# A change to a kernel

A Trainium2 kernel in Tile for eight cores. Each change is traced through the code before it is run; then its result is given, and at the end why.

## The inputs

From the reference program:

~~~python
D_MODEL = 1024
BATCH = 1
SEQ = 256
DEPTH = 1
N_HEADS = 8
HEAD_DIM = 64
ATTN_WIDTH = N_HEADS * HEAD_DIM
MOBA_BLOCK = 256
MOBA_TOPK = 3
Q_CHUNK = 64
NUM_BUCKETS = 32
MAX_DISTANCE = 128
POOL_WINDOWS = (2, 4, 8, 16)
POOL_GROUPS = 4
POOL_GROUP_DIM = 128
POOL_WIDTH = POOL_GROUPS * POOL_GROUP_DIM
N_BRANCHES = 2
IN_COLS = 3 * ATTN_WIDTH + POOL_WIDTH + N_BRANCHES * D_MODEL
N_EXPERTS = 32
TOP_K = 4
D_EXPERT = D_MODEL
SWIGLU_LIMIT = 7.0
SWIGLU_ALPHA = 1.702
EXPERT_BLOCK = 128
PLE_DIM = 256
RMS_EPS = 1e-6
kernel_name = "hybrid_moba_pool_moe_block"
_drawn_inputs = setup_float32
def setup_float32(seed: int = 0) -> dict:
    key = jax.random.key(0)
    ks = jax.random.split(key, 24)
    def nrm(k, shape, scale):
        return jax.random.normal(k, shape, jnp.float32) * scale
    D, E, F = D_MODEL, N_EXPERTS, D_EXPERT
    return {
        "x": nrm(ks[0], (BATCH, SEQ, D), 1.0),
        "p": nrm(ks[1], (DEPTH, BATCH, SEQ, PLE_DIM), 1.0),
        "rel_bias": nrm(ks[2], (NUM_BUCKETS, N_HEADS), 0.5),
        "norm_mix_g": 1.0 + nrm(ks[3], (DEPTH, D), 0.05),
        "w_in": nrm(ks[4], (DEPTH, D, IN_COLS), D ** -0.5),
        "pool_w": nrm(ks[5], (DEPTH, POOL_GROUPS, POOL_GROUP_DIM, POOL_GROUP_DIM), POOL_GROUP_DIM ** -0.5),
        "pool_scale": 1.0 + nrm(ks[6], (DEPTH, POOL_WIDTH), 0.1),
        "w_o_attn": nrm(ks[7], (DEPTH, ATTN_WIDTH, D), ATTN_WIDTH ** -0.5),
        "w_o_pool": nrm(ks[8], (DEPTH, POOL_WIDTH, D), POOL_WIDTH ** -0.5),
        "w_out": nrm(ks[9], (DEPTH, D, D), D ** -0.5),
        "norm_ffn_g": 1.0 + nrm(ks[10], (DEPTH, D), 0.05),
        "router_w": nrm(ks[11], (DEPTH, D, E), D ** -0.5),
        "router_b": nrm(ks[12], (DEPTH, E), 0.01),
        "w_gate_up": nrm(ks[13], (DEPTH, E, D, 2 * F), D ** -0.5),
        "b_gate_up": nrm(ks[14], (DEPTH, E, 2 * F), 0.02),
        "w_down": nrm(ks[15], (DEPTH, E, F, D), F ** -0.5),
        "b_down": nrm(ks[16], (DEPTH, E, D), 0.02),
        "norm_ple_g": 1.0 + nrm(ks[17], (DEPTH, D), 0.05),
        "w_ple_gate": nrm(ks[18], (DEPTH, D, D), D ** -0.5),
        "w_ple_proj": nrm(ks[19], (DEPTH, PLE_DIM, D), PLE_DIM ** -0.5),
        "norm_final_g": 1.0 + nrm(ks[20], (D,), 0.05),
    }
def setup_float32(seed=0):
    import zlib
    import numpy as np
    out = dict(_drawn_inputs(seed))
    spreads = {}
    factors = {'router_b': 2.729, 'b_gate_up': 6.04, 'b_down': 6.945, 'norm_ple_g': 7.255}
    for name, (base, spread) in spreads.items():
        noise = np.random.default_rng([zlib.crc32(name.encode()), seed]).standard_normal(out[name].shape)
        drawn = base * np.exp(spread * noise) if base else spread * noise
        out[name] = __import__('jax').numpy.asarray(drawn.astype(out[name].dtype))
    for name, factor in factors.items():
        out[name] = (out[name] * factor).astype(out[name].dtype)
    return out
def setup_inputs():
    return {k: jnp.asarray(v).astype(jnp.bfloat16) for k, v in setup_float32(0).items()}
~~~

## The kernel

This version passes the check below.

~~~python
import numpy as np
import concourse.bass as bass
from concourse import mybir
F32 = mybir.dt.float32
BF = mybir.dt.bfloat16
H16 = mybir.dt.float16
ALU = mybir.AluOpType
ACT = mybir.ActivationFunctionType
AX = mybir.AxisListType
AXES = ("core_a", "core_b", "hbm")
GROUPS = [list(range(8))]
EPS = 1e-6
def input_shard_spec():
    return {
        "w_in": (None, None, AXES),
        "rel_bias": (None, AXES),
        "w_gate_up": (None, AXES, None, None),
        "b_gate_up": (None, AXES, None),
        "w_down": (None, AXES, None, None),
        "b_down": (None, AXES, None),
    }
def _bucket_onehot():
    n = np.arange(256)
    large = 16 + (np.log(np.maximum(n, 1).astype(np.float32) / 16) / np.log(8.0) * 16).astype(np.int32)
    bucket = np.where(n < 16, n, np.minimum(large, 31))
    oh = np.zeros((33, 512), np.float32)
    for j in range(255):
        oh[32, j] = 1.0
    for j in range(255, 511):
        oh[bucket[j - 255], j] = 1.0
    oh[32, 511] = 1.0
    return oh
def _pool_tables():
    tabs = np.zeros((8, 128, 3, 128), np.float32)
    for d in range(8):
        w = (2, 4, 8, 16)[d // 2]
        a = np.zeros((256, 256), np.float32)
        for t in range(256):
            a[t, max(0, t + 1 - w):t + 1] = 1.0 / min(t + 1, w)
            a[t, t] -= 1.0
        at = a.T
        tabs[d, :, 0] = at[0:128, 0:128]
        tabs[d, :, 1] = at[0:128, 128:256]
        tabs[d, :, 2] = at[128:256, 128:256]
    return tabs
def kernel(tc, ins, outs):
    with (
        tc.sbuf_pool(name="main", bufs=1) as sb,
        tc.sbuf_pool(name="wts", bufs=31) as wpool,
        tc.sbuf_pool(name="work", bufs=2) as work,
        tc.psum_pool(name="ps", bufs=8) as psum,
        tc.tile_pool(name="dr", bufs=1, space=bass.MemoryType.DRAM) as dram,
    ):
        with tc.manual_schedule(engines={mybir.EngineType.PE, mybir.EngineType.DVE, mybir.EngineType.Activation, mybir.EngineType.SP}):
            _body(tc, ins, outs, sb, wpool, work, psum, dram)
def _body(tc, ins, outs, sb, wpool, work, psum, dram):
    nc = tc.nc
    V, S, G, T, SP = nc.vector, nc.scalar, nc.gpsimd, nc.tensor, nc.sync
    import ml_dtypes
    bf16 = ml_dtypes.bfloat16
    id_dram = nc.inline_tensor(np.eye(128).astype(bf16), name="identity")
    oh_dram = nc.inline_tensor(_bucket_onehot().astype(bf16), name="bucket_onehot")
    pool_dram = nc.inline_tensor(_pool_tables().reshape(8 * 128, 384).astype(np.float16), name="pool_tables")
    def ps(shape, dt=F32):
        return psum.tile(shape, dt, tag="b", name="b")
    pid = nc.partition_id()
    idb = sb.tile([128, 128], BF, name="idb")
    S.dma_start(out=idb[:], in_=id_dram[:, :])
    xt = sb.tile([128, 2, 1024], BF, tag="t3", name="xt")
    xv = ins["x"][0].rearrange("(a p) c -> p a c", p=128)
    for a in range(2):
        SP.dma_start(out=xt[:, a, :], in_=xv[:, a, :])
    gv = sb.tile([28, 128], BF, name="gv")
    S.dma_start(out=gv[0:8, :], in_=ins["norm_mix_g"][0].rearrange("(k p) -> k p", p=128))
    S.dma_start(out=gv[8:16, :], in_=ins["norm_ple_g"][0].rearrange("(k p) -> k p", p=128))
    S.dma_start(out=gv[16:24, :], in_=ins["norm_ffn_g"][0].rearrange("(k p) -> k p", p=128))
    S.dma_start(out=gv[24:28, :], in_=ins["pool_scale"][0].rearrange("(k p) -> k p", p=128))
    rb = sb.tile([33, 1], BF, name="rb")
    V.memset(rb[32:33, :], -1.0e30)
    S.dma_start(out=rb[0:32, :], in_=ins["rel_bias"][:, :])
    S.preload_act_table_set("natural_log_exp_and_others")
    stream = []
    def bulk(out, in_):
        i = SP.dma_start(out=out, in_=in_)
        if len(stream) >= 3:
            tc.add_manual_dep(i.ins, stream[-3].ins.name, mybir.DependencyInfo(mybir.DependencyClass.Sync, mybir.DependencyReason.DATA), reason="limit bulk loads in flight")
        stream.append(i)
    oh = sb.tile([33, 512], BF, name="oh")
    SP.dma_start(out=oh[:], in_=oh_dram[:, :])
    wv = ins["w_in"][0].rearrange("(k p) c -> p k c", p=128)
    win = []
    for h in range(2):
        t = wpool.tile([128, 4, 512], BF, tag="w", name="w")
        for k in range(2):
            SP.dma_start(out=t[:, 2 * k:2 * k + 2, :], in_=wv[:, 4 * h + 2 * k:4 * h + 2 * k + 2, :])
        win.append(t)
    gu_w, dn_w = {}, {}
    def gu_pieces():
        for P in range(2):
            for n in range(4):
                for kh in range(2):
                    for e in range(2):
                        t = wpool.tile([128, 4, 512], BF, tag="w", name="w")
                        src = ins["w_gate_up"][0, 2 * P + e].rearrange("(k p) f -> p k f", p=128)
                        bulk(t[:], src[:, 4 * kh:4 * kh + 4, 512 * n:512 * n + 512])
                        gu_w[P, n, e, kh] = t
                        yield
    gu_it = gu_pieces()
    def more(n=1):
        for _ in range(n):
            next(gu_it)
    ones32 = sb.tile([128, 1], F32, name="ones32")
    V.memset(ones32[:], 1.0)
    oneb = sb.tile([128, 128], BF, name="oneb")
    V.memset(oneb[:], 1.0)
    epst = sb.tile([128, 1], F32, name="epst")
    V.memset(epst[:], EPS)
    upb = sb.tile([128, 128], BF, name="upb")
    G.affine_select(out=upb[:], in_=oneb[:], pattern=[[1, 128]], compare_op=ALU.is_gt, fill=0.0, base=0, channel_multiplier=-1)
    iota = sb.tile([128, 64], F32, name="iota")
    G.iota(iota[:], pattern=[[1, 64]], base=0, channel_multiplier=0, allow_small_or_imprecise_dtypes=True)
    id32 = sb.tile([128, 128], F32, name="id32")
    idh = sb.tile([128, 128], H16, name="idh")
    q32 = sb.tile([128, 4, 32], F32, name="q32")
    ea = sb.tile([128, 2, 32], BF, name="ea")
    sel = sb.tile([128, 8, 64], BF, name="sel")
    def rsqrt_mean(out, ssum, n):
        S.activation(out, ssum, ACT.Ln, bias=epst[0:n, :], scale=1.0 / 1024)
        S.activation(out, out, ACT.Exp, scale=-0.5)
    hankel_d = dram.tile([1, 512], BF, name="hankel_d")
    bvec = sb.tile([1, 512], BF, name="bvec")
    more()
    pt = sb.tile([128, 3, 128], H16, name="pt")
    SP.dma_start(out=pt[:].rearrange("p a b -> p (a b)"), in_=pool_dram[bass.ds(pid * 128, 128), :])
    more()
    tps = []
    for k2 in range(4):
        tp = ps([128, 2, 256], BF)
        for kk in range(2):
            for a in range(2):
                T.transpose(tp[:, kk, 128 * a:128 * a + 128], xt[:, a, 128 * (2 * k2 + kk):128 * (2 * k2 + kk) + 128], idb[:])
        tps.append(tp)
    gT = sb.tile([128, 28], F32, name="gT")
    gps = ps([128, 28], BF)
    T.transpose(gps[:], gv[:], idb[0:28, 0:28])
    V.tensor_copy(gT[:], gps[:])
    bps = ps([1, 512])
    T.matmul(bps[:], lhsT=rb[:], rhs=oh[:], start=True, stop=True)
    xT = sb.tile([128, 8, 256], H16, tag="t4", name="xT")
    for k2 in range(4):
        if k2 % 2 == 0:
            V.tensor_tensor(out=xT[:, 2 * k2:2 * k2 + 2, :], in0=tps[k2][:], in1=gT[:, 2 * k2:2 * k2 + 2].unsqueeze(2).to_broadcast([128, 2, 256]), op=ALU.mult)
        else:
            for kk in range(2):
                S.activation(xT[:, 2 * k2 + kk, :], tps[k2][:, kk, :], ACT.Copy, scale=gT[:, 2 * k2 + kk:2 * k2 + kk + 1])
    V.tensor_copy(bvec[:], bps[:])
    V.tensor_copy(idh[:], idb[:])
    V.tensor_copy(id32[:], idb[:])
    ssq = sb.tile([128, 2], F32, name="ssq")
    rst = sb.tile([128, 2], F32, name="rst")
    junk = sb.tile([128, 2, 1024], BF, tag="t1", name="junk")
    for a in range(2):
        S.activation(junk[:, a, :], xt[:, a, :], ACT.Square, accum_out=ssq[:, a:a + 1])
    rsqrt_mean(rst[:], ssq[:], 128)
    SP.dma_start(out=hankel_d[:, :], in_=bvec[:])
    more(2)
    hk = sb.tile([128, 2, 256], BF, name="hk")
    hd = hankel_d[:, :]
    SP.dma_start(out=hk[:], in_=bass.AP(hd.tensor, hd.offset, [[1, 128], [128, 2], [1, 256]]))
    more()
    woa = sb.tile([64, 8, 2, 64], BF, name="woa")
    wop = sb.tile([128, 4, 2, 64], BF, name="wop")
    for h in range(2):
        SP.dma_start(out=woa[:, :, h, :], in_=ins["w_o_attn"][0].rearrange("(k p) (h c) -> p k h c", p=64, h=2)[:, :, h, bass.ds(pid * 64, 64)])
        more()
        SP.dma_start(out=wop[:, :, h, :], in_=ins["w_o_pool"][0].rearrange("(k p) (h c) -> p k h c", p=128, h=2)[:, :, h, bass.ds(pid * 64, 64)])
        more()
    pw = sb.tile([128, 4, 2, 128], BF, name="pw")
    SP.dma_start(out=pw[64:128], in_=ins["pool_w"][0].rearrange("g (j p) d -> p g j d", p=64))
    more()
    wout = sb.tile([128, 1024], BF, name="wout")
    for h in range(2):
        SP.dma_start(out=wout[64 * h:64 * h + 64, :], in_=ins["w_out"][0, 512 * h:512 * h + 512, :][bass.ds(pid * 64, 64), :])
        more()
    xo = sb.tile([128, 256], BF, name="xo")
    pown = sb.tile([32, 256], BF, name="pown")
    pov = ins["p"][0, 0].rearrange("(a r) c -> a r c", a=2)
    for q in range(4):
        for a in range(2):
            SP.dma_start(out=xo[32 * q + 16 * a:32 * q + 16 * a + 16, :],
                         in_=ins["x"][0, 128 * a:128 * a + 128, 256 * q:256 * q + 256][bass.ds(pid * 16, 16), :])
        more()
    rw = sb.tile([128, 8, 32], BF, name="rw")
    SP.dma_start(out=rw[:], in_=ins["router_w"][0].rearrange("(k p) e -> p k e", p=128))
    gffn = sb.tile([128, 256], BF, name="gffn")
    gfin = sb.tile([128, 256], BF, name="gfin")
    gf = ins["norm_ffn_g"][0, :]
    SP.dma_start(out=gffn[:], in_=bass.AP(gf.tensor, gf.offset, [[256, 4], [0, 32], [1, 256]]))
    rbias = sb.tile([32, 32], BF, name="rbias")
    SP.dma_start(out=rbias[:], in_=ins["router_b"][0:1, :].to_broadcast([32, 32]))
    more()
    bgu = sb.tile([128, 2048], BF, name="bgu")
    G.memset(bgu[:], 0.0)
    SP.dma_start(out=bgu[0:4, :], in_=ins["b_gate_up"][0])
    SP.dma_start(out=bgu[4:8, 0:1024], in_=ins["b_down"][0])
    more()
    gf = ins["norm_final_g"][:]
    SP.dma_start(out=gfin[:], in_=bass.AP(gf.tensor, gf.offset, [[256, 4], [0, 32], [1, 256]]))
    for a in range(2):
        SP.dma_start(out=pown[16 * a:16 * a + 16, :], in_=pov[a][bass.ds(pid * 16, 16), :])
    for _ in gu_it:
        pass
    wproj = sb.tile([128, 2, 1024], BF, name="wproj")
    wpg = {}
    def load_wpg(i):
        wpg[i] = wpool.tile([128, 2, 1024], BF, tag="w", name="w")
        bulk(wpg[i][:], ins["w_ple_gate"][0].rearrange("(k p) f -> p k f", p=128)[:, 2 * i:2 * i + 2, :])
    for q in range(4):
        for P in range(2):
            for e in range(2):
                t = wpool.tile([128, 8, 256], BF, tag="w", name="w")
                src = ins["w_down"][0, 2 * P + e].rearrange("(k p) f -> p k f", p=128)
                last = (q, P, e) == (3, 1, 1)
                for ks in (slice(0, 4), slice(4, 8)) if last else (slice(0, 8),):
                    bulk(t[:, ks], src[:, ks, 256 * q:256 * q + 256])
                dn_w[q, P, e] = t
        if q == 2:
            load_wpg(0)
    for i in range(1, 4):
        load_wpg(i)
    for k in range(2):
        bulk(wproj[:, k, :], ins["w_ple_proj"][0][128 * k:128 * k + 128, :])
    pj = sb.tile([128, 2, 512], H16, tag="t5", name="pj")
    pps = [ps([128, 512]) for a in range(2)]
    for k in range(8):
        for a in range(2):
            T.matmul(pps[a][:], lhsT=xT[:, k, 128 * a:128 * a + 128], rhs=win[k // 4][:, k % 4, :], start=(k == 0), stop=(k == 7))
    S.activation(pj[:, 0, :], pps[0][:], ACT.Copy, scale=rst[:, 0:1])
    V.tensor_scalar(out=pj[:, 1, :], in0=pps[1][:], scalar1=rst[:, 1:2], scalar2=None, op0=ALU.mult)
    rc = sb.tile([128, 8, 2, 64], H16, name="rc")
    with tc.collective(replica_groups=GROUPS, shared_outs=[rc[:]], sems=1) as cc:
        (sem,) = cc.sems
        cc.remote_dma_broadcast_einops(rc[:], pj[:], remote_sem=sem, rearrange="R p a (S c) -> S p R a c")
        cc.wait_inc(sem, 16, acquire=[rc[:]])
    r32 = sb.tile([128, 32], F32, name="r32")
    V.tensor_reduce(out=r32[:], in_=idb[:].rearrange("p (r j) -> p j r", r=4), axis=AX.X, op=ALU.add)
    V.tensor_copy(q32[:], r32[:].unsqueeze(1).to_broadcast([128, 4, 32]))
    V.memset(ea[:], 0.0)
    r16 = sb.tile([128, 16], F32, name="r16")
    V.tensor_reduce(out=r16[:], in_=idb[:].rearrange("p (r j) -> p j r", r=8), axis=AX.X, op=ALU.add)
    for a in range(2):
        V.tensor_copy(ea[:, a, 16 * a:16 * a + 16], r16[:])
    V.tensor_copy(sel[:], idb[:, 0:8].unsqueeze(2).to_broadcast([128, 8, 64]))
    qk = sb.tile([64, 2, 256], H16, name="qk")
    qkp = ps([64, 2, 256], H16)
    for r in range(2):
        for a in range(2):
            T.transpose(qkp[:, r, 128 * a:128 * a + 128], rc[:, r, a, :], idh[:])
    V.tensor_copy(qk[:], qkp[:])
    sp_ = ps([128, 2, 256])
    for a in range(2):
        T.matmul(sp_[:, a, :], lhsT=qk[:, 0, 128 * a:128 * a + 128], rhs=qk[:, 1, :], start=True, stop=True)
    sc = sb.tile([128, 2, 256], F32, tag="t6", name="sc")
    V.scalar_tensor_tensor(out=sc[:], in0=sp_[:], scalar=0.125, in1=hk[:, :, ::-1], op0=ALU.mult, op1=ALU.add)
    mx = sb.tile([128, 2], F32, name="mx")
    V.tensor_reduce(out=mx[:], in_=sc[:], axis=AX.X, op=ALU.max, negate=True)
    pr = sb.tile([128, 2, 256], H16, name="pr")
    sm = sb.tile([128, 2], F32, name="sm")
    for a in range(2):
        S.activation(pr[:, a, :], sc[:, a, :], ACT.Exp, bias=mx[:, a:a + 1], accum_out=sm[:, a:a + 1])
    rs = sb.tile([128, 2], F32, name="rs")
    V.reciprocal(rs[:], sm[:])
    for a in range(2):
        V.tensor_scalar(out=pr[:, a, :], in0=pr[:, a, :], scalar1=rs[:, a:a + 1], scalar2=None, op0=ALU.mult)
    ptp = ps([128, 3, 128], H16)
    for i, (a, kt) in enumerate(((0, 0), (1, 0), (1, 1))):
        T.transpose(ptp[:, i, :], pr[:, a, 128 * kt:128 * kt + 128], idh[:])
    pT = sb.tile([128, 3, 128], H16, name="pT")
    V.tensor_copy(pT[:], ptp[:])
    ap_ = ps([128, 256])
    T.matmul(ap_[0:64, 0:128], lhsT=rc[:, 2, 0, :], rhs=pT[:, 0, :], start=True, stop=True)
    T.matmul(ap_[0:64, 128:256], lhsT=rc[:, 2, 0, :], rhs=pT[:, 1, :], start=True, stop=False)
    T.matmul(ap_[0:64, 128:256], lhsT=rc[:, 2, 1, :], rhs=pT[:, 2, :], start=False, stop=True)
    T.matmul(ap_[64:128, 0:128], lhsT=rc[:, 3, 0, :], rhs=pt[:, 0, :], start=True, stop=True)
    T.matmul(ap_[64:128, 128:256], lhsT=rc[:, 3, 0, :], rhs=pt[:, 1, :], start=True, stop=False)
    T.matmul(ap_[64:128, 128:256], lhsT=rc[:, 3, 1, :], rhs=pt[:, 2, :], start=False, stop=True)
    am = sb.tile([128, 256], H16, name="am")
    V.tensor_copy(am[:], ap_[:])
    ag = sb.tile([128, 8, 256], H16, tag="t1", name="ag")
    with tc.collective(replica_groups=GROUPS, shared_outs=[ag[:]], sems=1) as cc:
        (sem,) = cc.sems
        cc.remote_dma_broadcast_einops(ag[:], am[:], remote_sem=sem, repeat="R p f -> S p R f")
        cc.wait_inc(sem, 16, acquire=[ag[:]])
    sg = sb.tile([128, 2, 256], F32, tag="t7", name="sg")
    for b in range(2):
        gp = ps([128, 256], H16)
        for h in range(2):
            for a in range(2):
                T.transpose(gp[64 * h:64 * h + 64, 128 * a:128 * a + 128], rc[:, 4 + 2 * b + h, a, :], idh[:])
        S.activation(sg[:, b, :], gp[:], ACT.Exp, scale=-1.0)
    S.activation(sg[:], sg[:], ACT.Ln, bias=ones32[:, 0:1])
    S.activation(sg[:], sg[:], ACT.Exp, scale=-1.0)
    pl = sb.tile([128, 4, 256], H16, tag="t5", name="pl")
    for g2 in range(2):
        plp = ps([128, 2, 256])
        for gg in range(2):
            g = 2 * g2 + gg
            for j in range(2):
                T.matmul(plp[:, gg, :], lhsT=pw[64:128, g, j, :], rhs=ag[64:128, 2 * g + j, :], start=(j == 0), stop=(j == 1))
        V.tensor_tensor(out=pl[:, 2 * g2:2 * g2 + 2, :], in0=plp[:], in1=gT[:, 24 + 2 * g2:26 + 2 * g2].unsqueeze(2).to_broadcast([128, 2, 256]), op=ALU.mult)
    oa = ps([128, 256])
    for r in range(8):
        T.matmul(oa[:], lhsT=woa[:, r].rearrange("p h c -> p (h c)"), rhs=ag[0:64, r, :], start=(r == 0), stop=(r == 7))
    op = ps([128, 256])
    for g in range(4):
        T.matmul(op[:], lhsT=wop[:, g].rearrange("p h c -> p (h c)"), rhs=pl[:, g, :], start=(g == 0), stop=(g == 3))
    m0 = sb.tile([128, 256], F32, name="m0")
    V.tensor_tensor(out=m0[:], in0=oa[:], in1=sg[:, 0, :], op=ALU.mult)
    m1 = sb.tile([128, 256], F32, name="m1")
    V.tensor_tensor(out=m1[:], in0=op[:], in1=sg[:, 1, :], op=ALU.mult)
    mT = sb.tile([128, 256], H16, name="mT")
    V.tensor_tensor(out=mT[:], in0=m0[:], in1=m1[:], op=ALU.add)
    x2p = sb.tile([128, 2, 1024], H16, tag="t3", name="x2p")
    for a in range(2):
        for n in range(2):
            xp = ps([128, 512])
            T.matmul(xp[:], lhsT=mT[:, 128 * a:128 * a + 128], rhs=wout[:, 512 * n:512 * n + 512], start=True, stop=True)
            if n == 0:
                V.tensor_copy(x2p[:, a, 512 * n:512 * n + 512], xp[:])
            else:
                S.activation(x2p[:, a, 512 * n:512 * n + 512], xp[:], ACT.Copy)
    rwf = sb.tile([128, 8, 32], F32, name="rwf")
    V.tensor_tensor(out=rwf[:], in0=rw[:], in1=gT[:, 16:24].unsqueeze(2).to_broadcast([128, 8, 32]), op=ALU.mult)
    rx = sb.tile([128, 4, 2, 256], H16, tag="t2", name="rx")
    with tc.collective(replica_groups=GROUPS, shared_outs=[rx[:]], sems=1) as cc:
        (sem,) = cc.sems
        for q in range(4):
            cc.remote_dma_broadcast_einops(rx[:, q], x2p[:, :, 256 * q:256 * q + 256], remote_sem=sem, rearrange="R (S j) a c -> S (R j) a c")
        cc.wait_inc(sem, 64, acquire=[rx[:]])
    x2s = ps([128, 256])
    for a in range(2):
        for q in range(4):
            T.matmul(x2s[32 * q:32 * q + 32, :], lhsT=ea[:, a, :], rhs=rx[:, q, a, :], start=(a == 0), stop=(a == 1), skip_group_check=True, tile_position=(0, 32 * q))
    x2 = sb.tile([128, 256], F32, name="x2")
    V.tensor_tensor(out=x2[:], in0=x2s[:], in1=xo[:], op=ALU.add)
    def own_rstd(src, nm):
        j2 = work.tile([128, 256], BF, name="j2")
        s1 = sb.tile([128, 1], F32, name="s1" + nm)
        S.activation(j2[:], src, ACT.Square, accum_out=s1[:])
        sp2 = ps([128, 1])
        T.matmul(sp2[:], lhsT=q32[:].rearrange("p a b -> p (a b)"), rhs=s1[:], start=True, stop=True)
        r1 = sb.tile([128, 1], F32, name="r1" + nm)
        rsqrt_mean(r1[:], sp2[:], 128)
        return r1
    r2 = own_rstd(x2[:], "ffn")
    hf = sb.tile([128, 256], BF, name="hf")
    V.scalar_tensor_tensor(out=hf[:], in0=x2[:], scalar=r2[:], in1=gffn[:], op0=ALU.mult, op1=ALU.mult)
    xTp = ps([128, 2, 128])
    for h in range(2):
        T.transpose(xTp[:, h, :], x2[:, 128 * h:128 * h + 128], id32[:])
    x2T = sb.tile([128, 2, 128], F32, name="x2T")
    V.tensor_copy(x2T[:], xTp[:])
    lp = ps([32, 32])
    for q in range(4):
        for h in range(2):
            T.matmul(lp[:], lhsT=x2T[:, h, 32 * q:32 * q + 32], rhs=rwf[:, 2 * q + h, :], start=(q + h == 0), stop=(q == 3 and h == 1))
    lg = sb.tile([32, 32], F32, name="lg")
    V.scalar_tensor_tensor(out=lg[:], in0=lp[:], scalar=r2[0:32, :], in1=rbias[:], op0=ALU.mult, op1=ALU.add)
    t8 = sb.tile([32, 8], F32, name="t8")
    V.max(out=t8[:], in_=lg[:])
    i8 = sb.tile([32, 8], mybir.dt.uint32, name="i8")
    V.max_index(out=i8[:], in_max=t8[:], in_values=lg[:])
    i8f = sb.tile([32, 8], F32, name="i8f")
    V.tensor_copy(i8f[:], i8[:])
    nm = sb.tile([32, 1], F32, name="nm")
    V.tensor_scalar(out=nm[:], in0=t8[:, 0:1], scalar1=-1.0, scalar2=None, op0=ALU.mult)
    eg = sb.tile([32, 4], F32, name="eg")
    es = sb.tile([32, 1], F32, name="es")
    S.activation(eg[:], t8[:, 0:4], ACT.Exp, bias=nm[:], accum_out=es[:])
    S.preload_act_table_set("silu_and_others")
    er = sb.tile([32, 1], F32, name="er")
    V.reciprocal(er[:], es[:])
    V.tensor_scalar(out=eg[:], in0=eg[:], scalar1=er[:], scalar2=None, op0=ALU.mult)
    wr = sb.tile([32, 32], F32, name="wr")
    for i in range(4):
        if i == 0:
            V.tensor_scalar(out=wr[:], in0=iota[0:32, 0:32], scalar1=i8f[:, 0:1], scalar2=eg[:, 0:1], op0=ALU.is_equal, op1=ALU.mult)
        else:
            wt_ = work.tile([32, 32], F32, name="wt_")
            V.tensor_scalar(out=wt_[:], in0=iota[0:32, 0:32], scalar1=i8f[:, i:i + 1], scalar2=eg[:, i:i + 1], op0=ALU.is_equal, op1=ALU.mult)
            V.tensor_tensor(out=wr[:], in0=wr[:], in1=wt_[:], op=ALU.add)
    hfa = sb.tile([128, 2, 1024], BF, tag="t1", name="hfa")
    wra = sb.tile([128, 2, 32], F32, name="wra")
    with tc.collective(replica_groups=GROUPS, shared_outs=[hfa[:], wra[:]], sems=1) as cc:
        (sem,) = cc.sems
        for q in range(4):
            cc.remote_dma_broadcast_einops(hfa[:, :, 256 * q:256 * q + 256], hf[32 * q:32 * q + 32, :], remote_sem=sem, repeat="R (a j) c -> S (R j) a c", sizes={"a": 2})
        cc.remote_dma_broadcast_einops(wra[:], wr[:], remote_sem=sem, repeat="R (a j) c -> S (R j) a c", sizes={"a": 2})
        cc.wait_inc(sem, 80, acquire=[hfa[:], wra[:]])
    vpid = V.partition_id()
    wl = sb.tile([128, 2, 4], F32, name="wl")
    V.tensor_copy(wl[:], wra[:, :, bass.ds(vpid * 4, 4)])
    mk = sb.tile([128, 2, 4], BF, name="mk")
    V.tensor_scalar(out=mk[:], in0=wl[:], scalar1=0.0, scalar2=None, op0=ALU.is_gt)
    cp = ps([128, 2, 4])
    T.matmul(cp[:, 0, :], lhsT=upb[:], rhs=mk[:, 0, :], start=True, stop=True)
    T.matmul(cp[:, 1, :], lhsT=oneb[:], rhs=mk[:, 0, :], start=True, stop=False)
    T.matmul(cp[:, 1, :], lhsT=upb[:], rhs=mk[:, 1, :], start=False, stop=True)
    pos = sb.tile([128, 2, 4], F32, name="pos")
    big = sb.tile([128, 2, 4], F32, name="big")
    V.tensor_scalar(out=big[:], in0=mk[:], scalar1=-1000.0, scalar2=1000.0, op0=ALU.mult, op1=ALU.add)
    V.tensor_tensor(out=pos[:], in0=cp[:], in1=big[:], op=ALU.add)
    one = sb.tile([128, 2, 4, 64], BF, name="one")
    onw = sb.tile([128, 2, 4, 64], BF, name="onw")
    for a in range(2):
        V.tensor_tensor(out=one[:, a], in0=iota[:].unsqueeze(1).to_broadcast([128, 4, 64]), in1=pos[:, a].unsqueeze(2).to_broadcast([128, 4, 64]), op=ALU.is_equal)
        V.tensor_tensor(out=onw[:, a], in0=one[:, a], in1=wl[:, a].unsqueeze(2).to_broadcast([128, 4, 64]), op=ALU.mult)
    hg = sb.tile([128, 8, 256], BF, tag="t4", name="hg")
    for k2 in range(4):
        gp2 = ps([128, 2, 256])
        for kk in range(2):
            for a in range(2):
                T.matmul(gp2[:, kk, :], lhsT=hfa[:, a, 128 * (2 * k2 + kk):128 * (2 * k2 + kk) + 128], rhs=one[:, a].rearrange("p e s -> p (e s)"), start=(a == 0), stop=(a == 1))
        if k2 % 2 == 0:
            V.tensor_copy(hg[:, 2 * k2:2 * k2 + 2, :], gp2[:])
        else:
            S.activation(hg[:, 2 * k2:2 * k2 + 2, :], gp2[:], ACT.Copy)
    cw = sb.tile([128, 2, 256], BF, name="cw")
    cwp = ps([128, 2, 256], BF)
    for P in range(2):
        for a in range(2):
            T.transpose(cwp[:, P, 128 * a:128 * a + 128], onw[:, a, 2 * P:2 * P + 2, :].rearrange("p e s -> p (e s)"), idb[:])
    V.tensor_copy(cw[:], cwp[:])
    hT = {}
    for P in range(2):
        hT[P] = sb.tile([128, 8, 128], BF, tag=f"t{6 + P}", name=f"hT{P}")
    def gate_up(P, n):
        gu = ps([128, 512])
        for k in range(9):
            for e in range(2):
                ge = 2 * P + e
                o = gu[64 * e:64 * e + 64, :]
                if k < 8:
                    T.matmul(o, lhsT=hg[:, k, 64 * ge:64 * ge + 64], rhs=gu_w[P, n, e, k // 4][:, k % 4, :], start=(k == 0), stop=False, skip_group_check=True)
                else:
                    T.matmul(o, lhsT=sel[:, ge, :], rhs=bgu[:, 512 * n:512 * n + 512], start=False, stop=True, skip_group_check=True)
        gl = work.tile([128, 256], F32, name="gl")
        V.tensor_scalar(out=gl[:], in0=gu[:, 0::2], scalar1=7.0, scalar2=None, op0=ALU.min)
        ln = work.tile([128, 256], F32, name="ln")
        V.tensor_scalar(out=ln[:], in0=gu[:, 1::2], scalar1=1.0, scalar2=8.0, op0=ALU.add, op1=ALU.min)
        si = work.tile([128, 256], F32, name="si")
        S.activation(si[:], gl[:], ACT.Silu, scale=1.702)
        hd_ = work.tile([128, 256], BF, name="hd_")
        V.scalar_tensor_tensor(out=hd_[:], in0=ln[:], scalar=-6.0, in1=si[:], op0=ALU.max, op1=ALU.mult)
        return hd_
    def hidden_T(P, n, hd_):
        htp = ps([128, 2, 128], BF)
        for i in range(2):
            T.transpose(htp[:, i, :], hd_[:, 128 * i:128 * i + 128], idb[:])
        S.activation(hT[P][:, 2 * n:2 * n + 2, :], htp[:], ACT.Copy, scale=1.0 / 1.702)
    prev = None
    for P in range(2):
        for n in range(4):
            hd_ = gate_up(P, n)
            if prev is not None:
                hidden_T(*prev)
            prev = (P, n, hd_)
    def down(q, P, paired):
        yp = ps([128, 256])
        def mm(e, k):
            o = yp[64 * e:64 * e + 64, :]
            if k == 0:
                T.matmul(o, lhsT=sel[:, 4 + 2 * P + e, :], rhs=bgu[:, 256 * q:256 * q + 256], start=True, stop=False, skip_group_check=True)
            else:
                T.matmul(o, lhsT=hT[P][:, k - 1, 64 * e:64 * e + 64], rhs=dn_w[q, P, e][:, k - 1, :], start=False, stop=(k == 8), skip_group_check=True)
        order = [(e, k) for k in range(9) for e in range(2)] if paired else [(e, k) for e in range(2) for k in range(9)]
        for e, k in order:
            mm(e, k)
        yb = work.tile([128, 256], BF, tag=f"yb{P}", name="yb")
        V.tensor_copy(yb[:], yp[:])
        return yb
    mo = sb.tile([128, 4, 2, 256], BF, tag="t3", name="mo")
    rm = [sb.tile([128, 2, 256], BF, name=f"rm{q}") for q in range(4)]
    def combine(q, yb):
        cb = [ps([128, 256]) for a in range(2)]
        for P in range(2):
            for a in range(2):
                T.matmul(cb[a][:], lhsT=cw[:, P, 128 * a:128 * a + 128], rhs=yb[P][:], start=(P == 0), stop=(P == 1))
        V.tensor_copy(mo[:, q, 0], cb[0][:])
        S.activation(mo[:, q, 1], cb[1][:], ACT.Copy)
    def own_scale(s1, nm):
        sp2 = ps([128, 1])
        T.matmul(sp2[:], lhsT=q32[:].rearrange("p a b -> p (a b)"), rhs=s1[:], start=True, stop=True)
        r1 = sb.tile([128, 1], F32, name="r1" + nm)
        rsqrt_mean(r1[:], sp2[:], 128)
        return r1
    x3 = sb.tile([128, 256], F32, name="x3")
    hpT = sb.tile([128, 4, 2, 32], BF, name="hpT")
    s3 = sb.tile([128, 1], F32, name="s3")
    j3 = sb.tile([128, 256], BF, name="j3")
    ple = {}
    def ple_quarter(q):
        if q == 0:
            ple["gz"] = ps([128, 256])
        qs = slice(32 * q, 32 * q + 32)
        xs = ps([128, 256])
        for a in range(2):
            T.matmul(xs[qs, :], lhsT=ea[:, a, :], rhs=rm[q][:, a, :], start=(a == 0), stop=(a == 1), skip_group_check=True, tile_position=(0, 32 * q))
        V.tensor_tensor(out=x3[qs, :], in0=xs[qs, :], in1=x2[qs, :], op=ALU.add)
        S.activation(j3[qs, :], x3[qs, :], ACT.Square, accum_out=s3[qs, :])
        hpp = ps([128, 2, 32])
        for h in range(2):
            T.transpose(hpp[:, h, :], x3[qs, 128 * h:128 * h + 128], id32[qs, qs])
        V.tensor_tensor(out=hpT[:, q], in0=hpp[:], in1=gneg[:, 2 * q:2 * q + 2].unsqueeze(2).to_broadcast([128, 2, 32]), op=ALU.mult)
        if q == 3:
            ple["r3"] = own_scale(s3, "ple")
        for h in range(2):
            for n in range(4):
                T.matmul(ple["gz"][32 * n:32 * n + 32, :], lhsT=hpT[:, q, h, :], rhs=wpg[q][:, h, 256 * n:256 * n + 256], start=(q + h == 0), stop=(q == 3 and h == 1), skip_group_check=True, tile_position=(0, 32 * n))
    with tc.collective(replica_groups=GROUPS, shared_outs=[r[:] for r in rm], sems=4) as cc:
        def send(q):
            cc.remote_dma_broadcast_einops(rm[q][:], mo[:, q], remote_sem=cc.sems[q], rearrange="R (S j) a c -> S (R j) a c")
        def recv(q):
            cc.wait_inc(cc.sems[q], 16, acquire=[rm[q][:]])
        y0 = down(0, 0, True)
        hidden_T(*prev)
        ybs = {0: y0, 1: down(0, 1, True)}
        S.preload_act_table_set("natural_log_exp_and_others")
        gneg = sb.tile([128, 8], F32, name="gneg")
        V.tensor_scalar(out=gneg[:], in0=gT[:, 8:16], scalar1=-1.0, scalar2=None, op0=ALU.mult)
        pTp = ps([128, 2, 32], BF)
        for k in range(2):
            T.transpose(pTp[:, k, :], pown[:, 128 * k:128 * k + 128], idb[0:32, 0:32])
        poT = sb.tile([128, 2, 32], BF, name="poT")
        V.tensor_copy(poT[:], pTp[:])
        for q in range(1, 4):
            y0 = down(q, 0, True)
            combine(q - 1, ybs)
            send(q - 1)
            recv(q - 1)
            if q >= 2:
                ple_quarter(q - 2)
            ybs = {0: y0, 1: down(q, 1, q < 3)}
        combine(3, ybs)
        send(3)
        recv(3)
        ple_quarter(2)
    ple_quarter(3)
    sgz = sb.tile([128, 256], F32, name="sgz")
    S.activation(sgz[:], ple["gz"][:], ACT.Exp, scale=ple["r3"][:])
    S.activation(sgz[:], sgz[:], ACT.Ln, bias=ones32[:, 0:1])
    S.activation(sgz[:], sgz[:], ACT.Exp, scale=-1.0)
    ppp = ps([128, 256])
    for k in range(2):
        for n in range(4):
            T.matmul(ppp[32 * n:32 * n + 32, :], lhsT=poT[:, k, :], rhs=wproj[:, k, 256 * n:256 * n + 256], start=(k == 0), stop=(k == 1), skip_group_check=True, tile_position=(0, 32 * n))
    x4 = sb.tile([128, 256], F32, name="x4")
    V.tensor_tensor(out=x4[:], in0=ppp[:], in1=sgz[:], op=ALU.mult)
    V.tensor_tensor(out=x4[:], in0=x4[:], in1=x3[:], op=ALU.add)
    s4 = sb.tile([128, 1], F32, name="s4")
    S.activation(j3[:], x4[:], ACT.Square, accum_out=s4[:])
    fo = sb.tile([128, 256], BF, name="fo")
    V.tensor_tensor(out=fo[:], in0=x4[:], in1=gfin[:], op=ALU.mult)
    r4 = own_scale(s4, "fin")
    fa = sb.tile([128, 2, 1024], BF, tag="t2", name="fa")
    ra = sb.tile([128, 2, 1], F32, name="ra")
    with tc.collective(replica_groups=GROUPS, shared_outs=[fa[:], ra[:]], sems=2) as cc:
        for q in range(4):
            cc.remote_dma_broadcast_einops(fa[:, :, 256 * q:256 * q + 256], fo[32 * q:32 * q + 32, :], remote_sem=cc.sems[0], repeat="R (a j) c -> S (R j) a c", sizes={"a": 2})
        cc.remote_dma_broadcast_einops(ra[:], r4[0:32, :], remote_sem=cc.sems[1], repeat="R (a j) c -> S (R j) a c", sizes={"a": 2})
        cc.wait_inc(cc.sems[0], 64, acquire=[fa[:]])
        cc.wait_inc(cc.sems[1], 16, acquire=[ra[:]])
    fs = sb.tile([128, 2, 1024], BF, tag="t4", name="fs")
    ov = outs[0][0].rearrange("(a p) c -> p a c", p=128)
    V.tensor_scalar(out=fs[:, 0, :], in0=fa[:, 0, :], scalar1=ra[:, 0, :], scalar2=None, op0=ALU.mult)
    SP.dma_start(out=ov[:, 0, :], in_=fs[:, 0, :])
    S.activation(fs[:, 1, :], fa[:, 1, :], ACT.Copy, scale=ra[:, 1, :])
    S.dma_start(out=ov[:, 1, :], in_=fs[:, 1, :])
~~~

## The check

Each version is built for the chip and then run in the instruction-level simulator with its race detector on. The run must end, and the outputs must be finite and agree with the reference within bounds. A version can fail by a data race, a semaphore race, a deadlock, NaN or inf, wrong values, a read of memory that it has not written, or a refusal by the build. The simulator fills memory that was never written with NaN and refuses most reads of bytes that still belong to an earlier tile. Tile gives a tile its slot at its first write; tiles of one tag take their slots in the order in which the code first writes them, while other ready work may be reordered; a deadlock over slots is found when the kernel is built.

## Change 1, to the kernel above

~~~diff
--- before.py
+++ after.py
@@ -10,6 +10,7 @@
 AXES = ("core_a", "core_b", "hbm")
 GROUPS = [list(range(8))]
 EPS = 1e-6
+CAP = 64
 def input_shard_spec():
     return {
         "w_in": (None, None, AXES),
@@ -46,7 +47,7 @@
 def kernel(tc, ins, outs):
     with (
         tc.sbuf_pool(name="main", bufs=1) as sb,
-        tc.sbuf_pool(name="wts", bufs=31) as wpool,
+        tc.sbuf_pool(name="wts", bufs=30) as wpool,
         tc.sbuf_pool(name="work", bufs=2) as work,
         tc.psum_pool(name="ps", bufs=8) as psum,
         tc.tile_pool(name="dr", bufs=1, space=bass.MemoryType.DRAM) as dram,
@@ -117,6 +118,8 @@
     V.memset(epst[:], EPS)
     upb = sb.tile([128, 128], BF, name="upb")
     G.affine_select(out=upb[:], in_=oneb[:], pattern=[[1, 128]], compare_op=ALU.is_gt, fill=0.0, base=0, channel_multiplier=-1)
+    acc = sb.tile([128, 2, 1024], BF, name="acc")
+    G.memset(acc[:], 0.0)
     iota = sb.tile([128, 64], F32, name="iota")
     G.iota(iota[:], pattern=[[1, 64]], base=0, channel_multiplier=0, allow_small_or_imprecise_dtypes=True)
     id32 = sb.tile([128, 128], F32, name="id32")
@@ -406,6 +409,10 @@
     T.matmul(cp[:, 0, :], lhsT=upb[:], rhs=mk[:, 0, :], start=True, stop=True)
     T.matmul(cp[:, 1, :], lhsT=oneb[:], rhs=mk[:, 0, :], start=True, stop=False)
     T.matmul(cp[:, 1, :], lhsT=upb[:], rhs=mk[:, 1, :], start=False, stop=True)
+    cnp = ps([128, 4])
+    for a in range(2):
+        T.matmul(cnp[:], lhsT=oneb[:], rhs=mk[:, a, :], start=(a == 0), stop=(a == 1))
+    cnt = sb.tile([1, 5], mybir.dt.int32, name="cnt")
     pos = sb.tile([128, 2, 4], F32, name="pos")
     big = sb.tile([128, 2, 4], F32, name="big")
     V.tensor_scalar(out=big[:], in0=mk[:], scalar1=-1000.0, scalar2=1000.0, op0=ALU.mult, op1=ALU.add)
@@ -415,6 +422,8 @@
     for a in range(2):
         V.tensor_tensor(out=one[:, a], in0=iota[:].unsqueeze(1).to_broadcast([128, 4, 64]), in1=pos[:, a].unsqueeze(2).to_broadcast([128, 4, 64]), op=ALU.is_equal)
         V.tensor_tensor(out=onw[:, a], in0=one[:, a], in1=wl[:, a].unsqueeze(2).to_broadcast([128, 4, 64]), op=ALU.mult)
+    V.tensor_copy(cnt[:, 0:4], cnp[0:1, :])
+    V.tensor_reduce(out=cnt[:, 4:5], in_=cnp[0:1, :], axis=AX.X, op=ALU.max)
     hg = sb.tile([128, 8, 256], BF, tag="t4", name="hg")
     for k2 in range(4):
         gp2 = ps([128, 2, 256])
@@ -434,6 +443,16 @@
     hT = {}
     for P in range(2):
         hT[P] = sb.tile([128, 8, 128], BF, tag=f"t{6 + P}", name=f"hT{P}")
+    def swiglu(gu, m):
+        gl = work.tile([128, 256], F32, name="gl")
+        V.tensor_scalar(out=gl[0:m, :], in0=gu[0:m, 0::2], scalar1=7.0, scalar2=None, op0=ALU.min)
+        ln = work.tile([128, 256], F32, name="ln")
+        V.tensor_scalar(out=ln[0:m, :], in0=gu[0:m, 1::2], scalar1=1.0, scalar2=8.0, op0=ALU.add, op1=ALU.min)
+        si = work.tile([128, 256], F32, name="si")
+        S.activation(si[0:m, :], gl[0:m, :], ACT.Silu, scale=1.702)
+        hd_ = work.tile([128, 256], BF, name="hd_")
+        V.scalar_tensor_tensor(out=hd_[0:m, :], in0=ln[0:m, :], scalar=-6.0, in1=si[0:m, :], op0=ALU.max, op1=ALU.mult)
+        return hd_
     def gate_up(P, n):
         gu = ps([128, 512])
         for k in range(9):
@@ -444,15 +463,7 @@
                     T.matmul(o, lhsT=hg[:, k, 64 * ge:64 * ge + 64], rhs=gu_w[P, n, e, k // 4][:, k % 4, :], start=(k == 0), stop=False, skip_group_check=True)
                 else:
                     T.matmul(o, lhsT=sel[:, ge, :], rhs=bgu[:, 512 * n:512 * n + 512], start=False, stop=True, skip_group_check=True)
-        gl = work.tile([128, 256], F32, name="gl")
-        V.tensor_scalar(out=gl[:], in0=gu[:, 0::2], scalar1=7.0, scalar2=None, op0=ALU.min)
-        ln = work.tile([128, 256], F32, name="ln")
-        V.tensor_scalar(out=ln[:], in0=gu[:, 1::2], scalar1=1.0, scalar2=8.0, op0=ALU.add, op1=ALU.min)
-        si = work.tile([128, 256], F32, name="si")
-        S.activation(si[:], gl[:], ACT.Silu, scale=1.702)
-        hd_ = work.tile([128, 256], BF, name="hd_")
-        V.scalar_tensor_tensor(out=hd_[:], in0=ln[:], scalar=-6.0, in1=si[:], op0=ALU.max, op1=ALU.mult)
-        return hd_
+        return swiglu(gu, 128)
     def hidden_T(P, n, hd_):
         htp = ps([128, 2, 128], BF)
         for i in range(2):
@@ -483,9 +494,11 @@
     rm = [sb.tile([128, 2, 256], BF, name=f"rm{q}") for q in range(4)]
     def combine(q, yb):
         cb = [ps([128, 256]) for a in range(2)]
+        for a in range(2):
+            T.matmul(cb[a][:], lhsT=idb[:], rhs=acc[:, a, 256 * q:256 * q + 256], start=True, stop=False)
         for P in range(2):
             for a in range(2):
-                T.matmul(cb[a][:], lhsT=cw[:, P, 128 * a:128 * a + 128], rhs=yb[P][:], start=(P == 0), stop=(P == 1))
+                T.matmul(cb[a][:], lhsT=cw[:, P, 128 * a:128 * a + 128], rhs=yb[P][:], start=False, stop=(P == 1))
         V.tensor_copy(mo[:, q, 0], cb[0][:])
         S.activation(mo[:, q, 1], cb[1][:], ACT.Copy)
     def own_scale(s1, nm):
@@ -517,13 +530,72 @@
         for h in range(2):
             for n in range(4):
                 T.matmul(ple["gz"][32 * n:32 * n + 32, :], lhsT=hpT[:, q, h, :], rhs=wpg[q][:, h, 256 * n:256 * n + 256], start=(q + h == 0), stop=(q == 3 and h == 1), skip_group_check=True, tile_position=(0, 32 * n))
+    def overflow(e):
+        wa, wb, hx, cx = (wpool.tile([128, 4, 512], BF, tag="w", name="w") for _ in range(4))
+        hTx = hx[:].rearrange("p a b -> p (a b)")[:, 0:1536].rearrange("p (k s) -> p k s", k=8)
+        cwx = cx[:].rearrange("p a b -> p (a b)")[:, 0:512].rearrange("p (m t) -> p m t", m=2)
+        ybx = cx[:].rearrange("p a b -> p (a b)")[:, 512:1024].rearrange("p (m t) -> p m t", m=2)
+        sizes = ((0, 128), (128, 64))
+        for b in range(3):
+            pb = work.tile([128, 2, 1], F32, name="pb")
+            V.tensor_scalar(out=pb[:], in0=pos[:, :, e:e + 1], scalar1=-float(CAP + 64 * b), scalar2=None, op0=ALU.add)
+            for a in range(2):
+                V.tensor_scalar(out=one[:, a, b, :], in0=iota[:], scalar1=pb[:, a, :], scalar2=None, op0=ALU.is_equal)
+                V.tensor_scalar(out=onw[:, a, b, :], in0=one[:, a, b, :], scalar1=wl[:, a, e:e + 1], scalar2=None, op0=ALU.mult)
+        for k in range(8):
+            gx = ps([128, 192])
+            for a in range(2):
+                T.matmul(gx[:], lhsT=hfa[:, a, 128 * k:128 * k + 128], rhs=one[:, a, 0:3].rearrange("p e s -> p (e s)"), start=(a == 0), stop=(a == 1))
+            V.tensor_copy(hg[:, k, 0:192], gx[:])
+        for i, (o, m) in enumerate(sizes):
+            cp2 = ps([128, 256], BF)
+            for a in range(2):
+                T.transpose(cp2[0:m, 128 * a:128 * a + 128], onw[:, a].rearrange("p e s -> p (e s)")[:, o:o + m], idb[:])
+            V.tensor_copy(cwx[0:m, i, :], cp2[0:m, :])
+        srcu = ins["w_gate_up"][0, e].rearrange("(k p) f -> p k f", p=128)
+        for n in range(4):
+            for h, t in enumerate((wa, wb)):
+                G.dma_start(out=t[:], in_=srcu[:, 4 * h:4 * h + 4, 512 * n:512 * n + 512])
+            for o, m in sizes:
+                gu = ps([128, 512])
+                for j in range(0, m, 64):
+                    T.matmul(gu[j:j + 64, :], lhsT=sel[:, e, :], rhs=bgu[:, 512 * n:512 * n + 512], start=True, stop=False, skip_group_check=True)
+                for k in range(8):
+                    T.matmul(gu[0:m, :], lhsT=hg[:, k, o:o + m], rhs=(wa, wb)[k // 4][:, k % 4, :], start=False, stop=(k == 7), skip_group_check=True)
+                hd_ = swiglu(gu, m)
+                htp = ps([128, 2, 128], BF)
+                for i in range(2):
+                    T.transpose(htp[:, i, 0:m], hd_[0:m, 128 * i:128 * i + 128], idb[0:m, 0:m])
+                S.activation(hTx[:, 2 * n:2 * n + 2, o:o + m], htp[:, :, 0:m], ACT.Copy, scale=1.0 / 1.702)
+        srcd = ins["w_down"][0, e].rearrange("(k p) f -> p k f", p=128)
+        for q in range(4):
+            t = (wa, wb)[q % 2][:].rearrange("p a b -> p (a b)").rearrange("p (k f) -> p k f", k=8)
+            G.dma_start(out=t, in_=srcd[:, :, 256 * q:256 * q + 256])
+            for i, (o, m) in enumerate(sizes):
+                yp = ps([128, 256])
+                for j in range(0, m, 64):
+                    T.matmul(yp[j:j + 64, :], lhsT=sel[:, 4 + e, :], rhs=bgu[:, 256 * q:256 * q + 256], start=True, stop=False, skip_group_check=True)
+                for k in range(8):
+                    T.matmul(yp[0:m, :], lhsT=hTx[:, k, o:o + m], rhs=t[:, k, :], start=False, stop=(k == 7), skip_group_check=True)
+                V.tensor_copy(ybx[0:m, i, :], yp[0:m, :])
+            for a in range(2):
+                cb = ps([128, 256])
+                for i, (o, m) in enumerate(sizes):
+                    T.matmul(cb[:], lhsT=cwx[0:m, i, 128 * a:128 * a + 128], rhs=ybx[0:m, i, :], start=(i == 0), stop=(i == 1))
+                V.tensor_tensor(out=acc[:, a, 256 * q:256 * q + 256], in0=cb[:], in1=acc[:, a, 256 * q:256 * q + 256], op=ALU.add)
+    hidden_T(*prev)
+    most = nc.values_load(cnt[0:1, 4:5], min_val=0, max_val=256)
+    with tc.If(most > CAP):
+        for e in range(4):
+            have = nc.values_load(cnt[0:1, e:e + 1], min_val=0, max_val=256)
+            with tc.If(have > CAP):
+                overflow(e)
     with tc.collective(replica_groups=GROUPS, shared_outs=[r[:] for r in rm], sems=4) as cc:
         def send(q):
             cc.remote_dma_broadcast_einops(rm[q][:], mo[:, q], remote_sem=cc.sems[q], rearrange="R (S j) a c -> S (R j) a c")
         def recv(q):
             cc.wait_inc(cc.sems[q], 16, acquire=[rm[q][:]])
         y0 = down(0, 0, True)
-        hidden_T(*prev)
         ybs = {0: y0, 1: down(0, 1, True)}
         S.preload_act_table_set("natural_log_exp_and_others")
         gneg = sb.tile([128, 8], F32, name="gneg")
~~~

### Trace

1. The diff in order.
 - `CAP = 64` is new.
 - Pool `wts` goes from 31 to 30 slots of 4096 bytes per partition.
 - `acc` [128,2,1024] BF is zeroed by `G.memset`.
 - `cnp` is a new PSUM tile of tag `b`, written by two matmuls.
 - `cnt` [1,5] int32 is written by two Vector instructions.
 - `swiglu(gu, m)` is lifted out of `gate_up`, tags `gl`, `ln`, `si`, `hd_`.
 - `combine` gains an identity matmul of `acc` in each bank, and `start=(P == 0)` becomes False.
 - `overflow(e)` is new: four `w` tiles, tag `pb`, PSUM tiles; it rewrites `one`, `onw`, `hg` and adds into `acc`.
 - `hidden_T(*prev)` moves ahead of the collective; two levels of `tc.If` over `values_load` are added.

2. Does SBUF still fit? Per partition: the `w` slots take 30 × 4096 = 122880. The tags t1 to t4 take 16384, t5 to t7 take 6144. `bgu`, `wproj` and the four `rm` take 12288; `woa`, `pw`, `wout`, `rc` 8192. With all remaining `main` tiles, small ones counted at 32 bytes, the old `main` total is about 73184. `acc` adds 4096 and `cnt` 32, giving 77312. `work` is 2 × 5248 = 10496, plus 64 for `pb`. The sum is about 210752, against about 208 KiB usable by the Trainium skill's SBUF page. The lost slot (4096) pays for `acc`; net growth is about 100 bytes. It fits, by about 2 KB.

3. Does 30 slots stall the load stream for ever? Tag `w` has 2 `win` + 32 gate/up + 16 down + 4 `wpg` = 54 tiles. Tile 31 is gate/up number 29. The `more` calls reach number 18 by `bgu`, so 29 comes in `for _ in gu_it`, after every `xt`, `win`, `pt`, `hk` and small load on SP. It waits for `win[0]`, freed by the projection, which needs only earlier loads. Tile 32 waits for `win[1]` likewise. Tile 33 waits for gate/up 1, freed by `gate_up(0, 0)`; all that precedes it (`wout`, `xo`, `rw`, `bgu`, `gfin`, `pown`) is already issued. The last, tile 54, waits for tile 24, which is gate/up 22. `gate_up(P, n)` uses only gate/up tiles in load order, four per trip, and tile 34 (the last gate/up) needs just tile 4 freed. No ring forms.

4. Do the overflow tiles find slots? After all `gate_up` trips, 20 tiles stay live (16 down, 4 `wpg`), leaving 10. `overflow(0)` takes `cx`, `wa`, `wb`, `hx` in first-write order: 4. They are dead when it ends, so `overflow(3)` finds them again even without older slots. No `w` tile is first written after the conditional, and the SP bulk loads are all earlier in program order.

5. PSUM: `cnp` is [128,4] in its own bank. Its writers are `start=(a == 0), stop=(a == 1)`, both lhsT `oneb`, rhs `mk`, all BF. Its readers are the two Vector instructions before `hg`'s copies. At `gp2`, `cp` and `cnp` hold two of eight banks and Vector reaches both reads before it must drain `gp2`. Inside the branch no outside PSUM tile is alive: `gz` is first written in `ple_quarter(0)`, later, and the moved `hidden_T` has drained. Each inner loop drains what it fills.

6. Is `cnt` whole before it is loaded? Columns 0:4 come from `V.tensor_copy(cnt[:, 0:4], cnp[0:1, :])`, column 4 from the max reduction. Counts up to 256 are exact in fp32. Each Vector instruction has one PSUM input; the int32 output lies in SBUF. A max is a selection rather than a sum, so rounding in accumulation does not arise. `values_load` and the branch machinery are not printed; the dependency comes from tile access tracking.

7. `combine`: does the start flag move lose a term? For q=0, bank a: identity × `acc[:, a, 0:256]` with start, then P=0 without, then P=1 with stop. The first clears bits over the bank and all 128 partitions and overwrites; the other two add. Two banks, one group each, so neither start clears the other's bits. Operands are BF on both sides. With `acc` zero the result equals the old sum. `acc` is fully written by the memset, so the untaken branch reads no NaN.

8. Which tokens go to overflow? `pos` is the exclusive rank, plus 1000 for unselected ones. The base path compares with `iota` 0..63, so ranks 0..63 are served. Blocks b=0,1,2 subtract 64, 128, 192 and serve ranks 64..255; an unselected token has at least 1000 − 192, no match. No token is counted twice. If `most` is at most 64 the branch adds nothing.

9. Are the overwritten operands dead? `hg` is last read by `gate_up`, `onw` by the `cw` transposes, `one` by the `gp2` matmuls, all earlier. `hfa` holds tag `t1`, with no later owner. `wl`, `pos`, `sel`, `bgu` and `hfa` are written before, under those names.

10. Shapes in `overflow`. `hTx` is 8 × 192 = 1536 of 2048 elements; `cwx` 0:512 and `ybx` 512:1024 do not overlap. Sizes (0,128) and (128,64) cover 192. For m=128 the bias starts at j=0 and j=64 cover quadrants 0–1 and 2–3, then eight matmuls accumulate over 0:128; for m=64 only j=0. Reads are confined to `0:m`: `swiglu` writes `hd_[0:m]`, the transposes read it with `idb[0:m, 0:m]`, and `cwx[0:m]`, `ybx[0:m]` match the K=m products. The weight view `(k f)` with k=8 refills the same 2048 elements. In `acc`'s update, `cb` is the only PSUM input.

11. Does the shared `swiglu` change the normal path? With m=128 every slice is the whole tile, and tags and order are the same. Moving `hidden_T` only brings forward hT[1]'s last columns; `down(0, 0)` reads hT[0]. Silu is still the preloaded set there; `natural_log_exp_and_others` is loaded after.

12. Could cores branching differently hang the collective? The conditional holds no remote transfer and stands before `tc.collective`. A core that branches is late, and peers wait for its `rm` data; semaphores still get 16 each. The loads inside use `G.dma_start`, and each wait on them and each reuse of `wa`/`wb` is Tile's dependency.

13. Weighing: no fault follows from the printed lines. The riskiest new access is `combine`'s read of `acc` across a conditional writer; `G.memset(acc[:], 0.0)` gives it defined contents and the branch stands ahead of it in program order. What remains is unprinted builder behaviour of nested conditionals under the manual schedule, and the narrow space margin. The forecast is a pass.

Verdict before the run: it passes the check (chance of passing: 77 in 100).

### Result

The version deadlocked.

~~~text
concourse.bass_interp.DeadlockException: Deadlock detected!
Tile w_921 (needed by I-902, BassTileConditionalBlock from kernel.py::588) is waiting for a slot of tag 'w' (without tag= or offset=, a tile's tag is its name) of pool 'wts' (bufs=30); only 20 of that tag's slots are held (by w_306, w_308, w_310, w_312, w_314, w_316, w_318, w_320, w_322, w_324, w_326, w_328, w_330, w_332, w_334, w_336, w_338, w_341, w_343, w_345), but this control-flow block can't start until as many are free as its body uses.
If the tiles on a line above must be live at the same time, raise bufs= for their tag or give some of them another tag.
Core 0, ins I-2478, InstMatmult from kernel.py::484 deadlocked waiting for instruction I-1293, InstMatmult from kernel.py::584 to start in instruction I-2478
Core 0, ins I-2478, InstMatmult from kernel.py::484 deadlocked waiting for instruction I-1686, InstMatmult from kernel.py::584 to start in instruction I-2478
Core 0, ins I-2478, InstMatmult from kernel.py::484 deadlocked waiting for instruction I-902, BassTileConditionalBlock from kernel.py::588 to start in instruction I-2478
Core 0, ins I-2479, InstMatmult from kernel.py::484 deadlocked waiting for instruction I-2478, InstMatmult from kernel.py::484 to start in instruction I-2479
Core 0, ins I-2479, InstMatmult from kernel.py::484 deadlocked waiting for instruction I-2472, InstMatmult from /opt
~~~

## Trying a fix

The build stops at block I-902, line 588, which recounts to `with tc.If(most > CAP):`. The message puts its condition on tag `w`: the block starts only when as many slots are free as its body uses. Twenty are held: 16 `w_down` and 4 `wpg` tiles, used only by later `down` and `ple_quarter`. Of `bufs=30`, 10 are free. `overflow(e)` creates four `w` tiles and is traced for four experts, so the body has 16; step 4 counted four, as if each call reused the last one's. The 20 cannot be released first: the matmul at 484, the bias product in `down`, waits for the block. The fault is the allocation inside `overflow`. A repair can supply one set of four for all calls, first written before the block. Raising `bufs` by six would not fit in SBUF.

~~~diff
--- before.py
+++ after.py
@@ -531,6 +531,9 @@
             for n in range(4):
                 T.matmul(ple["gz"][32 * n:32 * n + 32, :], lhsT=hpT[:, q, h, :], rhs=wpg[q][:, h, 256 * n:256 * n + 256], start=(q + h == 0), stop=(q == 3 and h == 1), skip_group_check=True, tile_position=(0, 32 * n))
+    ovt = [wpool.tile([128, 4, 512], BF, tag="w", name="w") for _ in range(4)]
+    for ot in ovt:
+        G.memset(ot[:], 0.0)
     def overflow(e):
-        wa, wb, hx, cx = (wpool.tile([128, 4, 512], BF, tag="w", name="w") for _ in range(4))
+        wa, wb, hx, cx = ovt
         hTx = hx[:].rearrange("p a b -> p (a b)")[:, 0:1536].rearrange("p (k s) -> p k s", k=8)
         cwx = cx[:].rearrange("p a b -> p (a b)")[:, 0:512].rearrange("p (m t) -> p m t", m=2)
~~~

Each of the four tiles gets its slot at `G.memset`, ahead of the block, once the gate/up tiles are freed: 24 of 30 slots are then held and the body asks for no new `w` slot. SBUF does not grow. Across experts Tile orders the reuse, as it does for `hg` and `one`. The body's `work` and PSUM tags need their slots free too; no outside tile should hold them there. Nested conditionals, not reached until now, remain the main risk. Chance of passing: 70 in 100.

The patched version passed the check.

The run confirms that one set of four tiles, first written before the block, is enough for the build and the check; the patched version was not run on a chip. It does not show whether the overflow branch was taken. The patch cures the fault and keeps the whole change. It adds four Pool memsets on every run, branch taken or not. The first write need not stand before the block: by the rule in the message, one shared set first written inside the block would ask for four slots, and ten were free.

## Why change 1 failed

The rule that decides comes from the message: a control-flow block starts only when as many slots of a tag are free as its body uses. That use is summed over all the nested arms, although the arms run one after another. The message prints no needed count; the sum is taken from the code.

Before the change no `w` tile was made inside a conditional, so each new tile waited only for its own slot.

On a chip. The build stops while the instructions are being ordered, so no program exists and nothing reaches a chip.

The trace in hindsight. Step 4 failed. It counted correctly "20 tiles stay live (16 down, 4 `wpg`), leaving 10", then said the four are "dead when it ends, so `overflow(3)` finds them again". That assumes slots are recycled between the four calls inside the outer `If`. The printed `for e in range(4)` over a body that creates four tiles, set against the step's own 10, gave the comparison to make once an `If` is known to be scheduled as one discrete unit. The same step's "No `w` tile is first written after the conditional" was right but answered another question.

Step 12 looked at the conditional for collectives and load dependencies, not for slots. Step 13's "no fault follows" falls with step 4, though it did name nested conditionals as an open risk. The space sum in step 2 and the load stream in step 3 hold: the patched version keeps both as they are and passes.

To carry over. When tiles of a pooled tag are created inside a Tile `If`, add up every tile the whole unrolled body makes of that tag, nested arms included, and compare the sum, or `bufs` where that is smaller, with the slots still free when the block starts; reuse between nested arms did not lower it here. The cap at `bufs` is inferred from the patched version, which passes although each `overflow` makes 42 PSUM tiles of tag `b`, 168 in the outer body, with `bufs=8`.
